# A change to a kernel

A Trainium2 kernel in raw Bass. Each change is traced through the code before it is run; then its result is given, and at the end why.

## The inputs

From the reference program:

~~~python
D_MODEL = 1024
BATCH = 1
SEQ = 512
DEPTH = 2
N_MIXERS = 2
N_DIFF_LAYERS = (DEPTH + 1) // 2
N_SWA_LAYERS = DEPTH // 2
DIFF_HEADS = 8
DIFF_HEAD_DIM = D_MODEL // DIFF_HEADS // 2
DIFF_Q_BLOCK = 128
SWA_Q_HEADS = 16
SWA_KV_HEADS = 4
SWA_GROUP = SWA_Q_HEADS // SWA_KV_HEADS
SWA_HEAD_DIM = D_MODEL // SWA_Q_HEADS
WINDOW = 128
SWA_BLOCK = WINDOW
ROPE_DIM = 64
ROPE_THETA = 10000.0
D_FF = 2816
CONV_WIDTH = 3
PLE_DIM = 256
EPS = 1e-6
DEPTH_2 = 1
CONV_CH = D_MODEL // 2
CONV_WIDTH_2 = 31
N_HEADS = 8
HEAD_DIM = 64
ATTN_WIDTH = N_HEADS * HEAD_DIM
D_FF_2 = ((8 * D_MODEL // 3 + 255) // 256) * 256
Q_BLOCK = 128
COL_SIZES = (2 * CONV_CH,
             ATTN_WIDTH,
             ATTN_WIDTH,
             ATTN_WIDTH,
             N_HEADS,
             D_MODEL,
             D_MODEL)
IN_COLS = sum(COL_SIZES)
COL_SPLITS = tuple(int(s) for s in np.cumsum(COL_SIZES)[:-1])
_drawn_inputs = setup_inputs
def setup_inputs(seed=0):
    out = dict(first_inputs(seed))
    for name, value in second_inputs(seed + 1).items():
        if name != "x":
            out[name + "_2"] = value
    return out
def setup_inputs(seed=0):
    import zlib
    import numpy as np
    out = dict(_drawn_inputs(seed))
    spreads = {}
    factors = {'ple_norm': 5.292,
     'swa_sinks': 8.0,
     'ffn_conv_b': 3.106,
     'g_mix_2': 5.589,
     'b_dw_2': 4.161,
     'g_conv_ln_2': 22.287,
     'b_conv_ln_2': 23.206,
     'g_q_2': 8.0,
     'g_k_2': 8.0,
     'g_ffn_2': 10.949}
    for name, (base, spread) in spreads.items():
        noise = np.random.default_rng([zlib.crc32(name.encode()), seed]).standard_normal(out[name].shape)
        drawn = base * np.exp(spread * noise) if base else spread * noise
        out[name] = __import__('jax').numpy.asarray(drawn.astype(out[name].dtype))
    for name, factor in factors.items():
        out[name] = (out[name] * factor).astype(out[name].dtype)
    return out
~~~

## The kernel

This version passes the check below. Parts that the changes do not touch are left out, as marked.

~~~python
from contextlib import ExitStack
import numpy as np
import concourse.bass as bass
from concourse import mybir
ALU = mybir.AluOpType
ACT = mybir.ActivationFunctionType
F32 = mybir.dt.float32
F32R = mybir.dt.float32r
I32 = mybir.dt.int32
AX = mybir.AxisListType.X
P = 128
T = 512
TB = T // P
# ... lines 14 to 19 left out
RAWS = 2
# ... lines 21 to 45 left out
SLAB0, BEFORE = {}, {}
_s, _count = 0, [0] * BANKS
for _name, _ns, _nt in STAGES:
    SLAB0[_name] = _s
# ... lines 50 to 54 left out
SLABS = _s
assert SLABS % RING == 0
JOIN = [("gate", m) for m in range(8)] + [("conv", q) for q in range(4)]
JOIN_SLAB, JOIN_TILE = {}, {}
# ... lines 59 to 97 left out
class Own:
    def __init__(self, eng, sem):
        self.eng, self.sem, self.n = eng, sem, 0
    def step(self, ins):
        ins.then_inc(self.sem, 1)
        self.n = self.n + 1
# ... lines 104 to 121 left out
    bank = banks[j % len(banks)]
    earlier = sum(banks[t % len(banks)] == bank for t in range(j))
    return bank, BEFORE[stage][bank] + earlier + i
def build(nc, xT, pT, posd, wts, par, con, lamd, outT):
    ctx = ExitStack()
    with ctx:
        def sb(name, shape, dt=F32):
            return ctx.enter_context(nc.sbuf_tensor(name, shape, dt))
        def sem(name):
            return ctx.enter_context(nc.semaphore(name))
        raw = sb("raw", [P, RAWS, D])
        whi = sb("whi", [P, RING, D], F32R)
        wlo = sb("wlo", [P, RING, D], F32R)
# ... lines 135 to 142 stand in the diff
        acc = sb("acc", [P, T])
        sq = sb("sq", [P, 2, T])
        cosT = sb("cosT", [P, T])
# ... lines 146 to 149 left out
        constR = sb("constR", [P, 3, P], F32R)
# ... lines 151 to 171 left out
        PS = ctx.enter_context(nc.psum_tensor("PS", [P, 8, T], F32))
# ... lines 173 to 187 left out
        def f32(a):
            return a.bitcast(F32)
# ... lines 190 to 200 left out
        OA = ar(5120, 8)
# ... lines 202 to 204 left out
        atmp, prob3, qraw3, OA3 = ar(0, 6), ar(0, 4), ar(2048, 2), ar(3072, 4)
        G, t3, gates = ar(0, 8), ar(4096, 2), ar(4096, 6)
        def join_gate_of(m):
            return gates[:, m, :] if m < 6 else sq[:, m - 6, :]
        apad = AR[:, 5120:5120 + CT * PADW].rearrange("p (c t) -> p c t", c=CT)
# ... lines 210 to 215 stand in the diff
        slab_done = sem("slab_done")
        tile_free = [sem(f"tile_free{n}") for n in range(BANKS)]
        par_in, con_in, pos_in, lam_in, p_in = (
# ... lines 219 to 226 left out
        vhi_ready, pad_ready = sem("vhi_ready"), sem("pad_ready")
        sin_ready, exchanged = sem("sin_ready"), [sem(f"exchanged{n}") for n in range(2)]
        swap_ready, rope_ready, qhi_ready, q_ready = (
            sem("swap_ready"), sem("rope_ready"), sem("qhi_ready"), sem("q_ready"))
        score_done, max_ready, exp_ready, prob_ready = (
            sem("score_done"), sem("max_ready"), sem("exp_ready"), sem("prob_ready"))
        trans_done, pthi_ready, pt_ready, pv_done, o_ready = (
            sem("trans_done"), sem("pthi_ready"), sem("pt_ready"), sem("pv_done"), sem("o_ready"))
# ... lines 235 to 237 left out
        obc_done, onorm_ready, ohi_ready, o_split = (
            sem("obc_done"), sem("onorm_ready"), sem("ohi_ready"), sem("o_split"))
# ... lines 240 to 252 left out
        chi_ready, c_split = sem("chi_ready"), sem("c_split")
        f_done, f_lin, f_exp, cum_ready, cchi_ready, cc_ready = (
            sem("f_done"), sem("f_lin"), sem("f_exp"), sem("cum_ready"), sem("cchi_ready"),
# ... lines 256 to 261 stand in the diff
        block = ctx.enter_context(nc.Block())
        NORMS = ["attn0", "ffn0", "ple0", "attn1", "ffn1", "ple1", "final", "mix", "ffn2"]
        SPLITS = [n for n in NORMS if n != "mix"]
        GAIN = {"attn0": ("attn_norm", 0), "attn1": ("attn_norm", 8), "ffn0": ("ffn_norm", 0),
                "ffn1": ("ffn_norm", 8), "ple0": ("ple_norm", 0), "ple1": ("ple_norm", 8),
                "final": ("both", 0), "ffn2": ("g_ffn", 0)}
        BUF = {"attn0": 0, "ffn0": 1, "ple0": 1, "attn1": 0, "ffn1": 1, "ple1": 1, "final": 0, "ffn2": 0}
        TAPS_A_TILE = 5
# ... lines 270 to 281 stand in the diff
            if kind == 2:
                lo, hi = max(qb - 1, 0), min(qb + 1, TB - 1)
                masks = [(qb - 1 - lo, 1)] * (qb > 0) + [(qb + 1 - lo, 2)] * (qb < TB - 1)
                return lo, hi - lo + 1, masks
            return 0, qb + 1, [(qb, 2)]
        SC0 = {1: 0, 2: 64, 3: 128}
# ... lines 288 to 294 stand in the diff
            p, r = (g + first) // 4, (g + first) % 4
            t, part, parts = {1: (2 * p - 2 + r // 2, r % 2, 2), 2: (p, r, 4),
                              3: (2 * p + r // 2, r % 2, 2)}[kind]
            return (t, part, parts) if t < NPROJ[kind] and part >= 0 else None
        PROJ = {1: "qk1", 2: "kq2", 3: "qk3"}
        AHEAD = {1: 1, 2: 2, 3: 1}
        HP = {1: 1, 2: 2, 3: 2}
        VALUES = {("v1", 0): (2, 3, 0, 1), ("v1", 1): range(TB), ("v2", 0): range(TB), ("v3", 0): range(TB)}
# ... lines 303 to 313 left out
        NPROJ = {1: 14, 2: 8, 3: 8}
# ... lines 315 to 340 left out
        def keys_of(buf, kind, g):
            v, half = buf.rearrange("p a t -> p (a t)"), g // GROUP % 2
            lo, n = {1: (1024 * half, 4), 2: (1536 * half, 6), 3: (2048 * (1 - half), 4 + 4 * half)}[kind]
            return v[:, lo:lo + n * 2 * P].rearrange("p (r c) -> p r c", c=2 * P)
        def row_of(kind, g, s, k):
            if kind == 1:
                return k
            qb = g % 4
            base = band(kind, qb - qb % 2)[0]
            return (3 if kind == 2 else 2 + 2 * (g // GROUP % 2)) * s + k - base
        def transposed(buf, kind, g, s):
            first, nb, _ = band(kind, g % 4)
# ... lines 353 to 357 left out
        def _(sp):
            def load(s, slot, freed):
                if freed is not None:
                    sp.wait_ge(lo_ready, freed)
                sp.dma_start(raw[:, slot, :], wts[s]).then_inc(raw_ready[slot], 16)
            for s in range(4):
                load(s, s % RAWS, s - 1 if s >= RAWS else None)
            def exchange(n):
                sp.wait_ge(sin_ready, n - 1)
                sp.wait_ge(rope_ready, n - 1)
                for to, of in ((0, 32), (32, 0), (64, 96), (96, 64)):
                    sp.dma_start(swap[to:to + 32, n % 2, :], qraw[of:of + 32, n % 2, :])\
                        .then_inc(exchanged[n % 2], 16)
            first = SLAB0["qk1"] + 6
            for s in range(4, (first + NPROJ[1] + 3) // 4 * 4):
# ... lines 373 to 379 stand in the diff
                bank, before = tile_of("down2.2", m // 4, m % 4)
                sp.wait_ge(tile_free[bank], before + 2)
                sp.dma_start(outT[:, m, :], X[:, m, :]).then_inc(out_stored, 16)
            sp.wait_ge(out_stored, 16 * KC)
        @block.gpsimd
        def _(pool):
            with pool.Fori(0, SLABS // 4) as i:
                for j in range(4):
                    pool.wait_ge(hi_ready, 4 * i + j + 1)
                    for c in (slice(0, D // 2), slice(D // 2, D)):
                        ins = pool.tensor_tensor(wlo[:, j, c], raw[:, j % RAWS, c],
                                                 f32(whi[:, j, c]), ALU.subtract)
                    ins.then_inc(lo_ready, 1)
        @block.tensor
        def _(pe):
            def mm(out, w, x, start, stop):
                return pe.matmul(out, w, x, start=start, stop=stop)
# ... lines 397 to 406 left out
            def tile(stage, i, j, hi, lo, nk, ready=None, halfway=None, first=0, end=None):
                s, slot, _ = slab_of(stage, i, j)
                bank, _ = tile_of(stage, i, j)
# ... lines 410 to 422 left out
            def norm_sum(norm):
                pe.wait_ge(sq_used, KC * (NORMS.index(norm) + 1))
                src, c = (R, TB) if norm == "mix" else (acc, 0)
# ... lines 426 to 428 left out
            def spread_norm(norm):
                pe.wait_ge(rcol_ready, NORMS.index(norm) + 1)
                src = {"mix": mixc[:, 0:TB], "final": mixc[:, TB:2 * TB]}.get(norm, rcol)
# ... lines 432 to 437 left out
            def tiles(stage, n, hi, lo, nk, ready, norm=None, lead=2, late=1,
# ... lines 439 to 442 left out
                for ks in (range(nk - late), range(nk - late, nk)):
                    for j in range(lead):
                        s, slot, _ = slab_of(stage, 0, j)
# ... lines 446 to 475 left out
            def values(stage, norm, slabs, width, parts, half=0, halfway=None):
                hi, lo, _ = split_of(norm)
                kk = KC // slabs
                for q in parts:
                    s, slot, _ = slab_of(stage, 0, half * slabs + q)
# ... lines 481 to 493 left out
            def project_qk(stage, norm, t, part=0, parts=1):
                hi, lo, _ = split_of(norm)
                s, slot, _ = slab_of(stage, 0, t)
# ... lines 497 to 505 left out
            def first_pair(stage, norm, meanwhile=None):
                hi, lo, ready = split_of(norm)
                for k in range(KC):
# ... lines 509 to 511 left out
                    for t in range(2):
                        s, slot, _ = slab_of(stage, 0, t)
# ... lines 514 to 516 left out
                        c = slice(k * P, k * P + P)
# ... lines 518 to 525 left out
                    pe.wait_ge(tile_free[bank], before + 2)
            def scores(kind, g):
                j, qb = g // 4, g % 4
# ... lines 529 to 541 stand in the diff
                for s in range(2):
                    n = SC0[kind] + 2 * g + s
                    back = {1: 2, 2: 4, 3: 3}[kind]
                    if n >= back:
                        pe.wait_ge(exp_ready, n - back + 1)
                    if kind == 2 and g == 1 and s == 1:
                        bank, before = tile_of("kq2", 0, 0)
                        pe.wait_ge(tile_free[bank], before + 2)
# ... lines 550 to 561 stand in the diff
                    if kind == 3:
                        h = 2 * j + s
                        mm(out, minusR[rows, h:h + 1].broadcast_to((64, P)), cc[rows, keys], False, False)
                for u in range(2):
                    for s, out in enumerate(outs):
                        rows = slice(64 * s, 64 * s + 64)
                        con = constR if u == 0 else constS
                        at = [block for block, _ in masks]
                        blocks = out.rearrange("p (b c) -> p b c", c=P)[:, at[0]:at[-1] + 1:2, :]
                        c = masks[0][1]
                        last = mm(blocks, con[rows, 0, :], con[rows, c:c + len(masks), :], False, u == 1)
                        if u == 1:
                            last.then_inc(score_done, 1)
# ... lines 575 to 586 left out
                                            source[:, k * P:k * P + P], ident)
                    last.then_inc(trans_done, 1)
            def outputs(kind, g):
# ... lines 590 to 596 stand in the diff
                vlo = Blo[1][:, 0:TB * nh * P].rearrange("p (k n c) -> p k n c", k=TB, n=nh)
                q0 = last_qb - 1
                spans = []
                for k in range(TB):
                    qs = [q for q in (q0, last_qb)
                          if band(kind, q)[0] <= k < band(kind, q)[0] + band(kind, q)[1]]
# ... lines 603 to 608 stand in the diff
                for n, (k, a, b, s) in enumerate(work):
                    head = {1: j, 2: 2 * (j // 4) + s, 3: 2 * j + s}[kind]
                    r, c = row_of(kind, g, s, k), (a - q0) * P
                    xs = [keys_of(buf, kind, g)[:, r, c:c + (b - a) * P] for buf in (pthi, ptlo)]
                    last = mm3(PS[:, 7, a * P:b * P], vhi[:, k, head, :], vlo[:, k, head, :],
                               xs[0], xs[1], n == 0, n == len(work) - 1)
                last.then_inc(pv_done, 1)
            def output_sums(h):
# ... lines 617 to 619 left out
                for q in range(4):
                    c = 4 * h + q
                    last = mm(PS[:, 6, c:c + 1], sq[:, h % 2, q * P:q * P + P], one, True, True)
# ... lines 623 to 634 left out
            def half_tile(stage, m, ks):
                s, slot, _ = slab_of(stage, 0, m // 2)
                first = 4 if stage == "o1b" else 0
# ... lines 638 to 640 left out
                for k in ks:
                    if m == 0:
                        pe.wait_ge(o_split, first + k + 1)
# ... lines 644 to 648 left out
            def attention(kind, norm, begin):
                steps = 4 * PAIRS[kind]
# ... lines 651 to 692 left out
            def gate_part(m, part):
                hi, lo, _ = split_of("final")
                s, slot, _ = slab_of("gb3", 0, m)
# ... lines 696 to 704 left out
            def head_sums(t):
                bank, _ = tile_of(*qk3(t))
# ... lines 707 to 711 left out
            def head_spread(t):
                bank, _ = tile_of(*qk3(t))
# ... lines 714 to 825 left out
            for q in range(4):
                s, slot, _ = slab_of("ao3", 0, q)
                two_tiles("ao3", s, slot, 2 * q, lambda k: pthi[:, k, :], lambda k: ptlo[:, k, :])
            for what, n in JOIN:
                s, slot, _ = slab_of("gc3", 0, JOIN_SLAB[what, n])
                first = JOIN_TILE[what, n]
# ... lines 832 to 851 left out
        def _(act):
            own = Own(act, act_step)
            def high(s, slot, half):
                act.wait_ge(raw_ready[slot % RAWS], 16 * half + 16)
                act.activation(whi[:, slot, :], raw[:, slot % RAWS, :], ACT.Copy)\
                   .then_inc(hi_ready, 1)
            def used(stage, i, j, more=True):
                s, slot, half = slab_of(stage, i, j)
# ... lines 860 to 862 left out
            def replaced(stage, j):
                s, slot, half = slab_of(stage, 0, j)
# ... lines 865 to 902 left out
            def values(stage, halves, slabs, width):
                for hf in halves:
                    for q in range(slabs):
                        if (stage, hf) == ("v1", 0) and q == slabs - 1:
                            used(stage, 0, q, False)
                        elif hf or (stage == "v3" and q >= 2):
# ... lines 909 to 916 stand in the diff
                            outs = [(Bhi[1][:, :].rearrange("p (k n) -> p k n", k=TB)
                                     [:, t, hf * T:hf * T + T], PS[:, bank, :])]
                        else:
                            outs = padded(stage, Bhi, PS[:, bank, 0:width], t)
                        for out, src in outs:
                            col = (mixc if stage == "v3" else rcol)[:, t:t + 1]
                            last = act.activation(out, src, ACT.Copy, scale=col)
                        last.then_inc(vhi_ready, 1)
            def swap_halves(stage, t, n):
                used(stage, 0, t, False)
                bank, _ = tile_of(stage, 0, t)
                if n >= 2:
                    act.wait_ge(rope_ready, n - 1)
                for to, of in ((0, 32), (32, 0), (64, 96), (96, 64)):
# ... lines 931 to 954 left out
            def prob_high(kind, g):
                blocks = band(kind, g % 4)[1]
                for s in range(HP[kind]):
                    n = PB0[kind] + HP[kind] * g + s
                    act.wait_ge(trans_done, n + 1)
                    if g // GROUP >= 2:
                        act.wait_ge(pv_done, PV0[kind] + g // GROUP - 1)
                    act.activation(transposed(pthi, kind, g, s), PS[:, 2 + n % 2, 0:blocks * P]
                                   .rearrange("p (k q) -> p k q", k=blocks), ACT.Copy)\
                       .then_inc(pthi_ready, 1)
            def evacuate(kind, j):
# ... lines 966 to 971 stand in the diff
                    act.wait_ge(osum_done, h - 1)
                act.activation(sq[:, h % 2, :], OA[:, h, :], ACT.Square).then_inc(osq_ready, 1)
# ... lines 974 to 976 left out
            def normed_high(h):
                act.wait_ge(onorm_ready, h + 1)
                act.activation(normed_halves(h)[0], OA[:, h, :], ACT.Copy, scale=gs[:, 0:1])\
                   .then_inc(ohi_ready, 1)
            def attention(kind):
                steps = 4 * PAIRS[kind]
# ... lines 983 to 987 left out
                for g in range(steps):
                    begun, halfway = finished(kind, g - 1), finished(kind, g - 2)
                    if g + 1 < steps:
                        exps(kind, g + 1)
                    if kind == 3 and begun is not None:
                        head_square(begun)
                    prob_high(kind, g)
                    if kind == 3 and halfway is not None:
                        head_high(halfway)
                    if kind < 3 and begun is not None:
                        q_high(*place_of(kind, begun))
# ... lines 999 to 1005 stand in the diff
                    if kind == 1:
                        if g in OROOTS:
# ... lines 1008 to 1010 left out
                    if kind == 3 and begun is not None:
                        head_root(begun)
                    done = finished(kind, g)
                    if done is not None and kind == 1:
# ... lines 1015 to 1018 left out
                    if done is not None and kind == 2:
                        swap_halves(PROJ[kind], done, place_of(kind, done)[0])
                    if kind == 2 and halfway is not None:
                        replaced("kq2", halfway)
                    if done is not None and kind == 3:
# ... lines 1024 to 1033 stand in the diff
                n0 = l * FC
                for p, n in enumerate(PARTS):
                    stage = f"up{l}.{p}"
                    def body(i):
                        for pair in range(2):
# ... lines 1039 to 1047 left out
                            if l < 2:
                                act.wait_ge(conv_done, 2 * (n0 + q) + 1)
                                src = cv
                            else:
                                freed(stage, i, 2 * pair)
                                src = us
                            act.activation(us[:, 2 * pair, :] if l < 2 else cv[:, 2 * pair, :],
                                           src[:, 2 * pair, :], ACT.Silu).then_inc(silu_ready, 1)
                            act.wait_ge(act_ready, n0 + q + 1)
                            act.activation(chunks(Bhi[ABUF[l]])[:, 2 * i + pair, :], av[:, pair, :],
                                           ACT.Copy).then_inc(ahi_ready, 1)
# ... lines 1059 to 1063 left out
            def embedding(l, nxt):
                for q in range(2):
                    for m in range(4):
# ... lines 1067 to 1070 left out
                        bank, _ = tile_of(f"pp{l}", 0, 4 * q + m)
# ... lines 1072 to 1086 left out
            def split_p(l):
                act.wait_ge(p_in, 16 * l + 16)
                for k in range(2):
                    act.activation(qkhi[:, 0, k, :], PT[:, k, :], ACT.Copy).then_inc(phi_ready, 1)
# ... lines 1091 to 1170 left out
            act.activation(wfhi[:, :], cpar("w_f", 0, KC * 8), ACT.Copy).then_inc(phi_ready, 1)
# ... lines 1172 to 1193 left out
            def head_square(t):
                act.wait_ge(rope_ready, QT0[3] + t + 1)
# ... lines 1196 to 1221 left out
            ins.then_inc(cchi_ready, 1)
# ... lines 1223 to 1283 left out
        def _(dve):
# ... lines 1285 to 1288 left out
            def scaled(out, stage, i, j):
                bank, _ = tile_of(stage, i, j)
                tt(out, PS[:, bank, :], R[:, :], ALU.mult).then_inc(tile_free[bank], 1)
            def low(norm, m):
                if norm in GAIN:
# ... lines 1294 to 1297 left out
                    stt(chunks(Blo[b])[:, m, :], X[:, m, :], gain(name, col, m),
                        f32(chunks(Bhi[b])[:, m, :]), ALU.mult, ALU.subtract).then_inc(x_split, 1)
            def add_square(norm, m, slot):
                c = KC * NORMS.index(norm) + m
                dve.wait_ge(sq_ready, c + 1)
                tt(acc[:, :], acc[:, :], sq[:, slot, :], ALU.add).then_inc(sq_used, 1)
# ... lines 1304 to 1326 left out
            def residual(stage, norm):
                if norm:
                    clear_sum()
                def body(i):
                    for j in range(4):
# ... lines 1332 to 1334 left out
                        tt(X[:, m, :], X[:, m, :], PS[:, bank, :], ALU.add)\
# ... lines 1336 to 1339 left out
            def values_low(stage, halves, width):
                n0 = {"v1": 0, "v2": 2 * TB, "v3": 3 * TB}[stage]
                for hf in halves:
                    for n, t in enumerate(VALUES[stage, hf]):
                        bank, _ = tile_of(stage, 0, hf * TB + t)
                        dve.wait_ge(vhi_ready, n0 + hf * TB + n + 1)
                        if stage == "v1":
                            v = [b[:, :].rearrange("p (k n) -> p k n", k=TB)[:, t, hf * T:hf * T + T]
# ... lines 1348 to 1354 stand in the diff
                            col = (mixc if stage == "v3" else rcol)[:, t:t + 1]
                            ins = stt(out, src, col, f32(hi), ALU.mult, ALU.subtract)
                            if q == 0 and len(parts) == 2:
                                own.step(ins)
                        ins.then_inc(tile_free[bank], 1)
            def zero_padding(stage):
                nh = 4 if stage == "v2" else 8
                for b in (Bhi[1], Blo[1]):
                    v = b[:, 0:TB * nh * P].rearrange("p (k two c) -> p k two c", two=2, c=P)
                    for u in range(2):
                        dve.memset(f32(v[:, :, u, 64 - 64 * u:P - 64 * u]), 0.0).then_inc(pad_ready, 1)
            def rope(stage, t, n):
                bank, before = tile_of(stage, 0, t)
                b = n % 2
                dve.wait_ge(swap_ready, n + 1 if n < 2 else n - QT0[2] + 3)
                if n >= 2:
                    dve.wait_ge(q_ready, n - 1)
# ... lines 1372 to 1376 left out
                tt(qraw[:, b, :], qraw[:, b, :], swap[:, b, :], ALU.add).then_inc(rope_ready, 1)
            def rope_sin(t):
                n = t + 2
                done("qk1", 0, t)
                bank, _ = tile_of("qk1", 0, t)
                dve.wait_ge(q_ready, n - 1)
# ... lines 1383 to 1391 left out
            def q_low(n, b, which):
                dve.wait_ge(qhi_ready, n + 1)
                stt(qklo[:, b, which, :], qraw[:, n % 2, :], (QSCALE, 1.0)[which],
                    f32(qkhi[:, b, which, :]), ALU.mult, ALU.subtract).then_inc(q_ready, 1)
            def maxima(kind, g):
                nb = band(kind, g % 4)[1]
                for s in range(2):
                    n = SC0[kind] + 2 * g + s
                    dve.wait_ge(score_done, n + 1)
                    src, c = PS[:, score_bank(kind, n), 0:nb * P], n % 4
# ... lines 1402 to 1407 left out
                if kind == 2:
# ... lines 1409 to 1414 left out
                    dve.wait_ge(max_ready, SC0[2] + 2 * g + 2)
                    tt(sdiff[:, c:c + 2], nmax[:, c:c + 2], minus_sinks, ALU.subtract)\
                        .then_inc(sdiff_ready, 1)
            def normalise(kind, g):
# ... lines 1419 to 1426 left out
                if kind == 1:
# ... lines 1428 to 1432 left out
                    stt(pr[:, b + 1, :], pr[:, b + 1, :], rinv[:, c:c + 1], pr[:, b, :],
                        ALU.mult, ALU.add).then_inc(prob_ready, 1)
# ... lines 1435 to 1440 left out
            def prob_low(kind, g):
                blocks = band(kind, g % 4)[1]
# ... lines 1443 to 1448 left out
            def norm_output(h):
                dve.wait_ge(obc_done, h + 1)
                tt(OA[:, h, :], OA[:, h, :], PS[:, spread_bank(h), :], ALU.mult).then_inc(onorm_ready, 1)
            def normed_low(h):
                dve.wait_ge(ohi_ready, h + 1)
                hi, lo = normed_halves(h)
                stt(lo, OA[:, h, :], gs[:, 0:1], f32(hi), ALU.mult, ALU.subtract).then_inc(o_split, 1)
# ... lines 1456 to 1458 left out
            def output_variance(b):
                c = slice(4 * BATCHES[b][0], 4 * BATCHES[b][1])
# ... lines 1461 to 1463 left out
                stt(epsq[:, c], PS[:, 6, c], 1.0 / P, epsq[:, c], ALU.mult, ALU.add)\
                    .then_inc(ovar_ready, 1)
            def add_half(stage, m):
                if m % 2:
                    done(stage, 0, m // 2)
                else:
# ... lines 1470 to 1475 stand in the diff
                dve.wait_ge(ohi_ready, OP0[3 if src is OA3 else 2] + c + 1)
                tt(lo, src[:, c, :], f32(hi), ALU.subtract).then_inc(o_split, 1)
            def attention(kind):
                steps = 4 * PAIRS[kind]
                if kind == 2:
                    maxima(kind, 1)
# ... lines 1482 to 1485 left out
                for g in range(steps):
                    begun, halfway = finished(kind, g - 1), finished(kind, g - 2)
                    if kind == 3 and g and halfway is not None:
                        head_inverse(halfway)
                    if g + AHEAD[kind] < steps:
                        maxima(kind, g + AHEAD[kind])
                    if kind == 3 and begun is not None:
# ... lines 1493 to 1511 left out
                    if kind == 3 and halfway is not None:
                        head_low(halfway)
                    if kind == 1 and finished(1, g) is not None:
                        rope_sin(finished(1, g))
                    if kind == 1:
# ... lines 1517 to 1520 left out
                        if g in SPREAD:
                            norm_output(SPREAD[g])
# ... lines 1523 to 1530 stand in the diff
                for p, n in enumerate(PARTS):
                    stage = f"up{l}.{p}"
                    def body(i):
                        for pair in range(2):
# ... lines 1535 to 1538 left out
                            if l < 2:
                                for u in range(2):
# ... lines 1541 to 1545 left out
                                    stt(c[:, 0:T - 1], x[:, 1:T], conv_w[:, l, 2, u, bass.ds(q, 1)],
                                        c[:, 0:T - 1], ALU.mult, ALU.add).then_inc(conv_done, 1)
# ... lines 1548 to 1571 left out
            def embedding(l, nxt):
                factor(f"ple{l}")
                clear_sum()
                for m in range(KC + 2):
# ... lines 1576 to 1578 left out
                    if 1 <= m <= KC:
# ... lines 1580 to 1583 left out
                        tt(X[:, c, :], X[:, c, :], PS[:, 7, :], ALU.add).then_inc(ple_added, 1)
# ... lines 1585 to 1597 left out
            for m in range(KC):
                dve.wait_ge(sq_ready, m + 1)
                tt(acc[:, :], acc[:, :], first_square(m), ALU.add).then_inc(sq_used, 1)
# ... lines 1601 to 1644 left out
            dve.tensor_reduce(lam[:, 0:2], M, AX, ALU.add).then_inc(consts_ready, 1)
# ... lines 1646 to 1679 left out
            for m in range(KC + 1):
                if m < KC:
                    add_half("o1b", m)
                if m:
# ... lines 1684 to 1690 stand in the diff
                rope("kq2a", t, QT0[2] + t)
            for t in range(2):
                q_low(QT0[2] + t, 0, 1 - t)
            values_low("v2", (0,), 256)
            maxima(2, 0)
            normalise(2, 0)
            rope("kq2", 0, QT0[2] + 2)
            attention(2)
            output_low(OA, 7)
# ... lines 1700 to 1707 left out
            for m in range(KC):
                c = KC * NORMS.index("mix") + m
                dve.wait_ge(sq_ready, c + 1)
                tt(R[:, :], R[:, :], sq[:, m % 2, :], ALU.add).then_inc(sq_used, 1)
# ... lines 1712 to 1725 left out
            def final_norm():
                dve.wait_ge(rspread, NORMS.index("mix") + 1)
                for m in range(KC):
                    ins = stt(X[:, m, :], X[:, m, :], cpar("final_norm", m), PS[:, 7, :], ALU.mult, ALU.mult)
                ins.then_inc(r_ready, 1)
            queue = [(c + u, w) for c in (0, 2) for w in range(TAPS) for u in range(2)]
            def taps(n):
                for _ in range(min(n, len(queue))):
                    c, w = queue.pop(0)
                    src = apad[:, c, w:w + T]
# ... lines 1736 to 1738 left out
                    if w == 0:
                        ins = ts(out, src, k, cpar("b_dw", c), ALU.mult, ALU.add)
                    else:
                        dve.wait_ge(dve_tap[c], w)
                        ins = stt(out, src, k, sums, ALU.mult, ALU.add)
                    if w == TAPS - 1:
                        ins.then_inc(taps_done, 1)
                    else:
                        ins.then_inc(dve_tap[c], 1)
# ... lines 1748 to 1764 left out
            def head_scaled(t):
                done(*qk3(t))
                bank, _ = tile_of(*qk3(t))
                if t >= 2:
                    dve.wait_ge(q_ready, QT0[3] + t - 1)
# ... lines 1770 to 1793 left out
            def head_norm(t):
                bank, _ = tile_of(*qk3(t))
                dve.wait_ge(hspread, t + 1)
                dve.wait_ge(rope_ready, QT0[3] + t + 1)
                tt(qraw3[:, t % 2, :], qraw3[:, t % 2, :], PS[:, bank, :], ALU.mult)\
                    .then_inc(tile_free[bank], 1)
            def head_low(t):
                _, b, u = place_of(3, t)
                dve.wait_ge(qhi_ready, QT0[3] + t + 1)
                stt(qklo[:, b, u, :], qraw3[:, u, :], gs[:, 1 + u:2 + u], f32(qkhi[:, b, u, :]),
                    ALU.mult, ALU.subtract).then_inc(q_ready, 1)
# ... lines 1805 to 1813 left out
            ins.then_inc(cc_ready, 1)
# ... lines 1815 to 1842 left out
            def join_conv(q):
                done("gc3", 0, JOIN_SLAB["conv", q])
                for u in range(2):
# ... lines 1846 to 1851 left out
                    tt(G[:, m, :], G[:, m, :], t, ALU.add).then_inc(a_ready, 1)
# ... lines 1853 to 1888 left out
    at = [0]
# ... lines 1890 to 1892 left out
    def tiles(w, cols, nk=KC, rows=None):
# ... lines 1894 to 1929 left out
    for half in range(2):
# ... lines 1931 to 1969 left out
        lo, hi = PCOLS[name]
# ... lines 1971 to 2015 left out
~~~

## The check

Each version is built for the chip and then run in the instruction-level simulator with its race detector on. The run must end, and the outputs must be finite and agree with the reference within bounds. A version can fail by a data race, a semaphore race, a deadlock, NaN or inf, wrong values, a read of memory that it has not written, or a refusal by the build. The simulator fills memory that was never written with NaN and refuses most reads of bytes that still belong to an earlier tile.

## Change 1, to the kernel above

~~~diff
--- before.py
+++ after.py
@@ -135,8 +135,8 @@
         X = sb("X", [P, KC, T])
         Bhi = [sb(f"Bhi{n}", [P, KC * T], F32R) for n in range(2)]
         Blo = [sb(f"Blo{n}", [P, KC * T], F32R) for n in range(2)]
-        qkhi = sb("qkhi", [P, 2, 2, T], F32R)
-        qklo = sb("qklo", [P, 2, 2, T], F32R)
+        qk = sb("qk", [P, 2, 2, 2, T], F32R)
+        qkhi, qklo = qk[:, 0], qk[:, 1]
         pthi = sb("pthi", [P, 6, T], F32R)
         ptlo = sb("ptlo", [P, 6, T], F32R)
         R = sb("R", [P, T])
@@ -210,6 +210,8 @@
         cvo = ar(7296, 4)
         frow = AR[0:8, 3072:3072 + 3 * T].rearrange("p (n t) -> p n t", n=3)
         angs = ar(5120, 6)
+        stackq = Bhi[1][:, TB * T:].rearrange("p (b s t) -> p b s t", b=2, s=2)
+        stackk = Blo[1][:, :].rearrange("p (h l t) -> p h l t", h=4, l=2)
         raw_ready = [sem(f"raw_ready{n}") for n in range(RAWS)]
         hi_ready = sem("hi_ready")
         lo_ready = sem("lo_ready")
@@ -256,6 +258,9 @@
             sem("cc_ready"))
         hsum_done, hsq_ready, hroot_ready = sem("hsum_done"), sem("hsq_ready"), sem("hroot_ready")
         hinv_ready, hspread = sem("hinv_ready"), sem("hspread")
+        qstacked = [sem(f"qstacked{n}") for n in range(2)]
+        kstacked = [sem(f"kstacked{n}") for n in range(2)]
+        part_ready = sem("part_ready")
         dve_tap = [sem(f"dve_tap{c}") for c in range(CT)]
         dve_step, act_step = sem("dve_step"), sem("act_step")
         out_stored = sem("out_stored")
@@ -270,12 +275,13 @@
         TAPS_A_STEP = (3, 3, 2, 1)
         ABUF = {0: 0, 1: 0, 2: 1}
         PAIRS = {1: 8, 2: 8, 3: 4}
-        def padded(stage, B, src, t):
+        def padded(stage, B, src, t, low=False):
             nh = 4 if stage == "v2" else 8
             v = B[1][:, 0:TB * nh * P].rearrange("p (k n c) -> p k n c", k=TB, n=nh)[:, t]
             v = v.rearrange("p (n two) c -> p n two c", two=2)
             s = src.rearrange("p (n two c) -> p n two c", two=2, c=64)
-            return [(v[:, :, u, 64 * u:64 * u + 64], s[:, :, u, :]) for u in range(2)]
+            at = [64 * u if not low else 64 - 64 * u for u in range(2)]
+            return [(v[:, :, u, at[u]:at[u] + 64], s[:, :, u, :]) for u in range(2)]
         def band(kind, qb):
             if kind == 1:
                 return 0, TB, []
@@ -288,7 +294,7 @@
         PB0 = {1: 0, 2: 32, 3: 96}
         GROUP = 2
         PV0 = {1: 0, 2: 16, 3: 32}
-        OP0 = {1: 0, 2: 8, 3: 16}
+        OP0 = {1: 0, 2: 8, 3: 24}
         QT0 = {1: 0, 2: 16, 3: 26}
         def piece(kind, g):
             first = 7 if kind == 1 else 8
@@ -373,7 +379,40 @@
                 if first <= s < first + NPROJ[1]:
                     exchange(s - first + 2)
                 load(s, s % RAWS, s - 1)
-            with sp.Fori((first + NPROJ[1] + 3) // 4, SLABS // 4) as i:
+            def stack_keys(kb):
+                n = QT0[2] + 2 * kb
+                sp.wait_ge(q_ready, n + 1)
+                for s in range(2):
+                    rows = slice(64 * s, 64 * s + 64)
+                    for to in range(0, P, 64):
+                        sp.dma_start(f32(stackk[to:to + 64, 2 * kb + s, :, :]), f32(qk[rows, :, kb, 1, :]))\
+                            .then_inc(kstacked[kb], 16)
+            def stack_queries(j):
+                b = j % 2
+                sp.wait_ge(q_ready, QT0[2] + (1 if j == 0 else j + 2) + 1)
+                if j >= 2:
+                    sp.wait_ge(score_done, SC0[2] + 8 * (j - 1))
+                for s in range(2):
+                    rows = slice(64 * s, 64 * s + 64)
+                    for half in range(2):
+                        to = 64 * (half ^ s)
+                        sp.dma_start(f32(stackq[to:to + 64, b, s, :]), f32(qk[rows, half, b, 0, :]))\
+                            .then_inc(qstacked[b], 16)
+            begin, of_k, of_q = SLAB0["kq2a"] // 4 * 4, SLAB0["kq2a"], SLAB0["kq2"]
+            end = -(-(of_q + NPROJ[2] + 6) // 4) * 4
+            stacks = {of_k + 6: (stack_keys, 0), of_k + 7: (stack_queries, 0),
+                      of_q + 6: (stack_keys, 1)}
+            for j in range(1, 8):
+                stacks[of_q + j + 6] = (stack_queries, j)
+            with sp.Fori((first + NPROJ[1] + 3) // 4, begin // 4) as i:
+                for j in range(4):
+                    load(4 * i + j, j % RAWS, 4 * i + j - 1)
+            for s in range(begin, end):
+                load(s, s % RAWS, s - 1)
+                if s in stacks:
+                    stack, n = stacks[s]
+                    stack(n)
+            with sp.Fori(end // 4, SLABS // 4) as i:
                 for j in range(4):
                     load(4 * i + j, j % RAWS, 4 * i + j - 1)
             for m in range(KC):
@@ -529,13 +568,16 @@
                 b = j % 2
                 kb = j // 4 if kind == 2 else b
                 first, nb, masks = band(kind, qb)
-                if g == 0 and kind > 1:
+                if g == 0 and kind == 3:
                     pe.wait_ge(swapped_ready, 2)
                 if g == {2: 1, 3: 0}.get(kind):
                     all_values(kind)
-                if qb == 0:
-                    pe.wait_ge(q_ready, QT0[kind] + {1: 2 * j + 2, 2: 2 if j == 0 else j + 3,
-                                                     3: 2 * j + 2}[kind])
+                if qb == 0 and kind == 2:
+                    pe.wait_ge(qstacked[b], 64 * (j // 2 + 1))
+                    if j % 4 == 0:
+                        pe.wait_ge(kstacked[kb], 64)
+                elif qb == 0:
+                    pe.wait_ge(q_ready, QT0[kind] + 2 * j + 2)
                     if kind == 3 and j == 0:
                         pe.wait_ge(cc_ready, 1)
                 outs = []
@@ -550,12 +592,21 @@
                     rows, cols = slice(64 * s, 64 * s + 64), slice(qb * P, qb * P + P)
                     keys = slice(first * P, (first + nb) * P)
                     out = PS[:, score_bank(kind, n), 0:nb * P]
+                    if kind == 2:
+                        for half in range(2):
+                            mm(out, stackq[:, b, s, cols], stackk[:, 2 * kb + s, half, keys],
+                               half == 0, False)
+                        blocks = out.rearrange("p (b c) -> p b c", c=P)
+                        at, c = [block for block, _ in masks], masks[0][1]
+                        mm(blocks[:, at[0]:at[-1] + 1:2, :], constR[:, 0, :], constR[:, c:c + len(masks), :],
+                           False, True).then_inc(score_done, 1)
+                        continue
                     last = mm3(out, qkhi[rows, b, 0, cols], qklo[rows, b, 0, cols],
                                qkhi[rows, kb, 1, keys], qklo[rows, kb, 1, keys], True, kind == 1)
                     if kind == 1:
                         last.then_inc(score_done, 1)
                     outs.append(out)
-                if kind == 1:
+                if kind < 3:
                     return
                 for s, out in enumerate(outs):
                     rows = slice(64 * s, 64 * s + 64)
@@ -590,7 +641,9 @@
                 j, last_qb = g // 4, g % 4
                 heads = HP[kind]
                 pe.wait_ge(pt_ready, PB0[kind] + heads * (g + 1))
-                if last_qb == GROUP - 1 and OP0[kind] + j:
+                if kind == 2:
+                    pe.wait_ge(o_ready, OP0[2] + g // GROUP)
+                elif last_qb == GROUP - 1 and OP0[kind] + j:
                     pe.wait_ge(o_ready, OP0[kind] + j)
                 nh = {1: 8, 2: 4, 3: 8}[kind]
                 vhi = Bhi[1][:, 0:TB * nh * P].rearrange("p (k n c) -> p k n c", k=TB, n=nh)
@@ -603,6 +656,17 @@
                     if qs:
                         spans.append((len(qs) == 2, k, qs[0], qs[-1] + 1))
                 spans.sort(reverse=True)
+                if kind == 2:
+                    for s in range(2):
+                        head = 2 * (j // 4) + s
+                        for n, (_, k, a, b) in enumerate(spans):
+                            r, c = row_of(kind, g, s, k), (a - q0) * P
+                            out = PS[:, 7, 2 * P * s + c:2 * P * s + (b - q0) * P]
+                            for half, buf in enumerate((pthi, ptlo)):
+                                last = mm(out, vhi[:, k, head, :], keys_of(buf, kind, g)[:, r, c:c + (b - a) * P],
+                                          n == 0 and half == 0, n == len(spans) - 1 and half == 1)
+                    last.then_inc(pv_done, 1)
+                    return
                 work = [(k, a, b, 0) for _, k, a, b in spans]
                 if kind != 1:
                     work += [(k, a, b, 1) for _, k, a, b in reversed(spans)]
@@ -909,8 +973,8 @@
                             used(stage, 0, hf * slabs + q)
                     if hf == 0:
                         act.wait_ge(rcol_ready, 1 + NORMS.index({"v1": "attn0", "v2": "attn1", "v3": "mix"}[stage]))
-                        if stage != "v1":
-                            act.wait_ge(pad_ready, {"v2": 4, "v3": 8}[stage])
+                        if stage == "v3":
+                            act.wait_ge(pad_ready, 4)
                     for t in VALUES[stage, hf]:
                         bank, _ = tile_of(stage, 0, hf * TB + t)
                         if stage == "v1":
@@ -966,6 +1030,11 @@
                 act.wait_ge(pv_done, PV0[kind] + (j + 1) * (4 // GROUP))
                 act.activation((OA3 if kind == 3 else OA)[:, j, :], PS[:, 7, :], ACT.Copy)\
                    .then_inc(o_ready, 1)
+            def evacuate_part(e):
+                act.wait_ge(pv_done, PV0[2] + e + 1)
+                j, c = e // 2, slice(2 * P * (e % 2), 2 * P * (e % 2) + 2 * P)
+                act.activation(OA[0:64, j, c], PS[64:128, 7, 0:2 * P], ACT.Copy).then_inc(part_ready, 1)
+                act.activation(OA[64:128, j, c], PS[0:64, 7, 2 * P:4 * P], ACT.Copy).then_inc(part_ready, 1)
             def output_square(h):
                 act.wait_ge(o_ready, h + 1)
                 if h >= 2:
@@ -999,7 +1068,9 @@
                     if kind == 2:
                         for c in OSPLIT.get(g, ()):
                             output_high(OA, c)
-                    if g % 4 == 0 and g:
+                    if kind == 2 and g % GROUP == 0 and g:
+                        evacuate_part(g // GROUP - 1)
+                    if kind != 2 and g % 4 == 0 and g:
                         evacuate(kind, g // 4 - 1)
                         if kind == 1:
                             output_square(g // 4 - 1)
@@ -1024,10 +1095,13 @@
                         used(*qk3(done))
                     if kind == 3 and g == steps - 1:
                         used("gb3", 0, 0)
-                evacuate(kind, PAIRS[kind] - 1)
+                if kind == 2:
+                    evacuate_part(steps // GROUP - 1)
+                else:
+                    evacuate(kind, PAIRS[kind] - 1)
             def output_high(src, c):
                 hi = pthi[:, c, :] if src is OA3 else chunks(Bhi[0])[:, c, :]
-                act.wait_ge(o_ready, (OP0[3] if src is OA3 else OP0[2]) + c + 1)
+                act.wait_ge(o_ready, OP0[3] + c + 1 if src is OA3 else OP0[2] + 2 * c + 2)
                 act.activation(hi, src[:, c, :], ACT.Copy).then_inc(ohi_ready, 1)
             def feed_forward(l, last=False):
                 root(f"ffn{l}")
@@ -1348,7 +1422,7 @@
                                  for b in (Blo[1], Bhi[1])]
                             parts = [(v[0], PS[:, bank, :], v[1])]
                         else:
-                            lo = padded(stage, Blo, PS[:, bank, 0:width], t)
+                            lo = padded(stage, Bhi if stage == "v2" else Blo, PS[:, bank, 0:width], t, stage == "v2")
                             hi = padded(stage, Bhi, PS[:, bank, 0:width], t)
                             parts = [(a, s, b) for (a, s), (b, _) in zip(lo, hi)]
                         for q, (out, src, hi) in enumerate(parts):
@@ -1470,6 +1544,15 @@
                     dve.wait_ge(half_done, m // 2 + (5 if stage == "o1b" else 1))
                 bank, _ = tile_of(stage, 0, m)
                 tt(X[:, m, :], X[:, m, :], PS[:, bank, :], ALU.add).then_inc(tile_free[bank], 1)
+            def add_parts(e):
+                j, c = e // 2, slice(2 * P * (e % 2), 2 * P * (e % 2) + 2 * P)
+                for s in range(2):
+                    rows = slice(64 * s, 64 * s + 64)
+                    dve.wait_ge(part_ready, 2 * e + s + 1)
+                    ins = tt(OA[rows, j, c], OA[rows, j, c], PS[rows, 7, 2 * P * s:2 * P * s + 2 * P], ALU.add)
+                    if s == 0:
+                        own.step(ins)
+                ins.then_inc(o_ready, 1)
             def output_low(src, c):
                 hi, lo = ((pthi[:, c, :], ptlo[:, c, :]) if src is OA3 else
                           (chunks(Bhi[0])[:, c, :], chunks(Blo[0])[:, c, :]))
@@ -1523,8 +1606,12 @@
                         if g in OTILE:
                             add_half("o1a", OTILE[g])
                     if kind == 2:
+                        if g and g % GROUP == 0:
+                            add_parts(g // GROUP - 1)
                         for c in OSPLIT.get(g, ()):
                             output_low(OA, c)
+                if kind == 2:
+                    add_parts(steps // GROUP - 1)
             def feed_forward(l):
                 factor(f"ffn{l}")
                 n0 = l * FC
@@ -1684,7 +1771,6 @@
                     low_and_add("ffn0", m - 1, (m - 1) % 2)
             feed_forward(0)
             embedding(0, "attn1")
-            zero_padding("v2")
             factor("attn1")
             rope_tables()
             for t in range(2):
~~~

### Trace

1. Hunks in order.
- `qk` [P,2,2,2,T] replaces `qkhi`/`qklo`, at equal size.
- `stackq` is Bhi[1] columns 2048..4095; `stackk` is Blo[1] columns 0..4095.
- New semaphores: `qstacked[2]`, `kstacked[2]`, `part_ready`.
- `padded` gains `low`.
- `OP0[3]` goes from 16 to 24.
- SP gets `stack_keys`, `stack_queries` and a split load loop.
- Kind-2 scores use stacked K=128 operands and one mask matmul.
- Kind-2 outputs use bank 7, columns 256*s.
- ACT: pad_ready limit 4, `evacuate_part`, new o_ready wait in `output_high`.
- DVE: v2 low halves into Bhi[1], `add_parts`, `zero_padding("v2")` removed.

2. Stacked algebra. For s=0, stackq rows 0:64 hold q hi and 64:128 q lo; `64 * (half ^ s)` flips this for s=1. stackk holds k hi (l=0) and k lo (l=1) in both row halves. The two matmuls give (qhi+qlo)·khi and (qhi+qlo)·klo, which is complete. The slice `f32(qk[rows, :, kb, 1, :])` is [64,2,512], matching the destination. Both sides are F32, so no DMA cast is asked of SP.

3. Mask. Previously constR and constS each contributed 64 rows. `constR[:, 0, :]` against `constR[:, c:...]` contracts all 128 rows at once. For qb=1, at=[0,2] and c=1 gives two blocks; for qb=0, at=[1] and c=2 gives one. Shapes agree. The writer of constR is in left-out lines.

4. Are the DMA counts right? Four DMAs of 16 make 64 per stack. Pair j waits `64 * (j // 2 + 1)`: j=0 64, j=2 128, j=6 256. Stack j for j>=2 first waits score_done 64+8*(j-1); at j=2 that is 72, pair 0 finished. Thus neither stackq reuse nor two fills of one semaphore overlap. Keys: kb=0 waits q_ready QT0+1, kb=1 QT0+3, matching tiles 0 and 2; query 0 needs tile 1, count 2, and query j for j>=1 needs tile j+2, count j+3.

5. Can SP stall the slab stream? Load s waits lo_ready s-1, so load of_q+j+6 follows the split of slab of_q+j+4, which replaces slab of_q+j. In the ACT loop tile t=2 finishes at g=3, q_high is at g=4, replaced at g=5; stack 2 then issues, and scores for g=8 start near PE step 6. ACT step 5 needs only PE step 5. Query 7: finished g=23, replaced g=25, pair 7 begins g=28. `end` covers of_q+13. Calls around kq2a on ACT are left out; no cycle appears in the printed lines.

6. Value padding. For u=0 the 128 columns are [hi|lo], for u=1 [lo|hi]. All four 64-column parts of a head pair are written, so no memset is needed, and 4*4*128=2048 columns stay below stackq. Remaining zero_padding("v3") yields four increments, matching `pad_ready, 4`.

7. Outputs. s=0 uses bank 7 columns 0..255, s=1 columns 256..511. The second start clears has_written bits over the bank, but group s=0 is finished and its data stays. For q0=0 spans k=0,1 cover both blocks and come first; k=2 covers q1. Row placement agrees with `evacuate_part` and `add_parts`.

8. Do ACT and DVE meet in bank 7? `add_parts` for s=0 waits `part_ready, 2*e+1`, met by ACT's first copy. ACT's second copy reads PS[0:64, 7, 256:512] while DVE may read PS[0:64, 7, 0:256]. That is the same bank and quadrants, with no order. The Trainium skill's PSUM page says read against read collides on the chip too. This is a real hazard; whether the check reports a pair of reads is not shown by the printed lines.

9. o_ready counts. Kind 1 leaves 8. Sixteen add_parts bring it to 24. The PE wait OP0[2]+e for e=0 is 8, e=7 is 15, e=15 is 23. `output_high(OA, c)` waits 8+2c+2: c=0 10, c=7 24. Kind 3 starts from 24, so `OP0[3] = 24` is right for o_ready, and kind 3's first evacuation follows a PE wait for 24.

10. Who else uses OP0[3]? `output_low`, untouched, has `dve.wait_ge(ohi_ready, OP0[3 if src is OA3 else 2] + c + 1)`. This is ohi_ready, not o_ready. Its increments: `normed_high` one per head, 8; `output_high(OA, c)` one per c, 8; `output_high(OA3, c)` one per c, at most 4, since `OA3` is `ar(3072, 4)` and PAIRS[3]=4. The total is 20. The change doubles o_ready increments in kind 2 but leaves ohi_ready at one per chunk.

11. Could an unseen increment raise the total? In the old version OP0[3]=16 gave waits 17..20, matching 8+8 earlier increments and four for OA3. Now c=0 waits for 25 and c=3 for 28, against 20. DVE stops at the first `output_low(OA3, 0)`; its `o_split` increment never comes, while the ao3 projection reads pthi/ptlo chunks and later X updates belong to DVE. The call site itself is left out, but the OA3 branch and ao3's operands imply it. The SP output stage waits on tile_free from DVE and so never finishes.

12. Kind 2 `output_low(OA, c)` still waits 8+c+1 (9..16), met by the kind-2 output_high increments. The fault is confined to kind 3.

13. Weighing. The ohi_ready wait of 25 against 20 stops every schedule. The bank 7 overlap of step 8 comes earlier in the run, but is a pair of reads and depends on the detector counting it. The forecast is a hang in the third attention, with a bank conflict as the lesser possibility.

Verdict before the run: it deadlocks (chance of passing: 3 in 100).

### Result

The version failed with a data race.

~~~text
PsumBankConflict: PSUM bank conflict (core 0): DVE READ(PS) and the earlier Activation READ(PS) both use PSUM bank 7, partitions 0-31, and nothing orders them: the earlier instruction is Activation instruction #512 and engine DVE is only synchronized with Activation instructions through #511.
Prior Instruction I-11326 : ACT Activation out=[dt.float32@AR_set+603136:[[9344, 64], [1, 256]]] in=[dt.float32@PS_set+3840:[[4096, 64], [1, 256]], 0, 1, 0] func=ActivationFunctionType.Copy  update:S[part_ready]++1
Current Instruction I-14966 : DVE TensorTensor wait:S[part_ready]>=1 out=[dt.float32@AR_set+5120:[[9344, 64], [1, 256]]] in=[dt.float32@AR_set+5120:[[9344, 64], [1, 256]], dt.float32@PS_set+3584:[[4096, 64], [1, 256]]] op=AluOpType.add  update:S[dve_step]++1
~~~

## Trying a fix

Step 8 found this fault: Activation #512 reads `PS[0:64, 7, 256:512]`, while the DVE read of columns 0 to 255 holds only `part_ready` at 1, hence #511. `add_parts` must wait for both copies. Step 10's `ohi_ready` count is a second slip and is mended too.

~~~diff
--- before.py
+++ after.py
@@ -1547,7 +1547,7 @@
             def add_parts(e):
                 j, c = e // 2, slice(2 * P * (e % 2), 2 * P * (e % 2) + 2 * P)
+                dve.wait_ge(part_ready, 2 * e + 2)
                 for s in range(2):
                     rows = slice(64 * s, 64 * s + 64)
-                    dve.wait_ge(part_ready, 2 * e + s + 1)
                     ins = tt(OA[rows, j, c], OA[rows, j, c], PS[rows, 7, 2 * P * s:2 * P * s + 2 * P], ALU.add)
                     if s == 0:
@@ -1557,5 +1557,5 @@
                 hi, lo = ((pthi[:, c, :], ptlo[:, c, :]) if src is OA3 else
                           (chunks(Bhi[0])[:, c, :], chunks(Blo[0])[:, c, :]))
-                dve.wait_ge(ohi_ready, OP0[3 if src is OA3 else 2] + c + 1)
+                dve.wait_ge(ohi_ready, OP0[2] + (PAIRS[2] if src is OA3 else 0) + c + 1)
                 tt(lo, src[:, c, :], f32(hi), ALU.subtract).then_inc(o_split, 1)
             def attention(kind):
~~~

Waiting for `2 * e + 2` puts both Activation reads of bank 7 before either DVE read, and the next part cannot reach the bank before `o_ready`. The OA3 waits return to 17 to 20, which the 8 + 8 + 4 increments meet. The copies need nothing from DVE's sums of the same part, so no cycle appears. What remains is risk in the left-out schedules and in the stacked operands, which this run may not have reached; a pass is likelier than not. Chance of passing: 77 in 100.

The patched version passed the check.

The run confirms that one wait for `2 * e + 2` orders the bank 7 reads, and no further fault showed; the patched version was not run on a chip. It gives up only the overlap of DVE's first sum with ACT's second copy, which was the hazard itself. The `ohi_ready` hunk was not tested alone, so the pass does not prove the hang of the failing version. The forecast's doubts about left-out schedules did not come true.

## Why change 1 failed

The deciding rule is in the Trainium skill's PSUM page: two engines on one bank and quadrant at once collide, reads against reads included and disjoint columns too. Before the change `evacuate` alone read bank 7 for a finished kind 2 pair, and DVE took no part, so no such pair of reads existed there.

On the same page, overlapping reads raised `PSUM_COLLISION` and mostly returned wrong data, so the results on a chip would likely be wrong where the two reads overlap in time. This kernel was not run on one.

The second slip has its own rule: a wait's offset must count the increments of the semaphore that it names. `OP0[3]` served both `o_ready` and `ohi_ready` while both stood at 16 before kind 3. The change doubled only the first in kind 2.

The trace in hindsight. Step 8 found the true pair but left it open: "whether the check reports a pair of reads is not shown by the printed lines". The check lists data races, and the PSUM page states that reads against reads collide.

Step 13 then ranked it below the hang, though it wrote that the overlap "comes earlier in the run". It made the conflict depend on whether the detector counts a pair of reads. The message shows that it does, and that it asks whether anything orders the two accesses. No wait does, and the pair is met in kind 2 at e=0, before any kind 3 work.

The second fault of steps 10 and 11 stands by recount of the printed increments, with the OA3 call site left out as step 11 says. The failing run stopped before reaching it, so the hang was not run.

To carry over. When two of TensorE, ScalarE and VectorE use one PSUM bank and quadrant, check that the waits order each access of the one against every access of the other there, disjoint columns and pure reads included. An unordered pair found early in the program ranks ahead of a certain hang later on.
